# A change to a kernel

A Trainium2 kernel in Tile. Each change is traced through the code before it is run; then its result is given, and at the end why.

## The inputs

From the reference program:

~~~python
D_MODEL = 1024
BATCH = 1
SEQ = 256
DEPTH = 1
GRID_W = 64
CTX_LEN = 256
EPS = 1e-6
S5_WIDTH = D_MODEL
S5_GROUP = 16
S5_GROUPS = S5_WIDTH // S5_GROUP
S5_STATE = 64
S5_DT_MIN = 1e-3
S5_DT_MAX = 1e-1
SSD_WIDTH = 2 * D_MODEL
SSD_HEADDIM = 64
SSD_HEADS = SSD_WIDTH // SSD_HEADDIM
SSD_GROUPS = 8
SSD_HPG = SSD_HEADS // SSD_GROUPS
SSD_STATE = 128
SSD_CONV = 5
SSD_CHUNK = 128
SSD_CONV_DIM = SSD_WIDTH + 2 * SSD_GROUPS * SSD_STATE
SSD_DT_MIN = 1e-3
SSD_DT_MAX = 1e-1
IN_STATE_COLS = S5_WIDTH + SSD_CONV_DIM + 2 * SSD_HEADS
IN_COLS = IN_STATE_COLS + SSD_WIDTH + 2 * D_MODEL
IN_SPLITS = (S5_WIDTH, S5_WIDTH + SSD_CONV_DIM, IN_STATE_COLS, IN_STATE_COLS + SSD_WIDTH, IN_STATE_COLS + SSD_WIDTH + D_MODEL)
N_EXPERTS = 32
TOP_K = 4
D_EXPERT = D_MODEL
SWIGLU_ALPHA = 1.702
SWIGLU_LIMIT = 7.0
MOE_BLOCK = 128
kernel_name = 'hybrid_s5_ssd_moe_dit_block'
~~~

The reference program's inputs, by name, type and shape:

~~~text
x: float32 [1, 256, 1024]
c: float32 [1, 1024]
ctx: float32 [1, 256, 1024]
c_ctx: float32 [1024]
ada_w: float32 [1, 1024, 6144]
ada_b: float32 [1, 6144]
norm_mix_w: float32 [1, 1024]
w_in: float32 [1, 1024, 9280]
s5_lam_re: float32 [1, 2, 64, 64]
s5_lam_im: float32 [1, 2, 64, 64]
s5_log_dt: float32 [1, 2, 64]
s5_b_re: float32 [1, 2, 64, 64, 16]
s5_b_im: float32 [1, 2, 64, 64, 16]
s5_c_re: float32 [1, 2, 64, 16, 64]
s5_c_im: float32 [1, 2, 64, 16, 64]
s5_d: float32 [1, 1024]
s5_glu_w: float32 [1, 1024, 1024]
s5_glu_b: float32 [1, 1024]
ssd_conv_w: float32 [1, 5, 4096]
ssd_conv_b: float32 [1, 4096]
ssd_dt_bias: float32 [1, 2, 32]
ssd_a_log: float32 [1, 2, 32]
ssd_d: float32 [1, 32]
ssd_norm_w: float32 [1, 2048]
w_branch_a: float32 [1, 1024, 1024]
w_branch_b: float32 [1, 2048, 1024]
w_out: float32 [1, 1024, 1024]
norm_ffn_w: float32 [1, 1024]
router_w: float32 [1, 1024, 32]
router_b: float32 [1, 32]
moe_w_gate: float32 [1, 32, 1024, 1024]
moe_b_gate: float32 [1, 32, 1024]
moe_w_up: float32 [1, 32, 1024, 1024]
moe_b_up: float32 [1, 32, 1024]
moe_w_down: float32 [1, 32, 1024, 1024]
moe_b_down: float32 [1, 32, 1024]
final_norm_w: float32 [1024]
~~~

## The kernel

This version passes the check below. Parts that the changes do not touch are left out, as marked.

~~~python
import math
from contextlib import ExitStack
import concourse.bass as bass
import concourse.tile as tile
from concourse import mybir
from concourse.masks import make_identity
F32 = mybir.dt.float32
F32R = mybir.dt.float32r
BF16 = mybir.dt.bfloat16
I32 = mybir.dt.int32
U32 = mybir.dt.uint32
AF = mybir.ActivationFunctionType
ALU = mybir.AluOpType
ET = mybir.EngineType
PSUM = bass.MemoryType.PSUM
DRAM = bass.MemoryType.DRAM
P = 128
D = 1024
KD = D // P
NTOK = 256
EPS = 1e-6
NE = 32
NG = 8
CAP = 64
NBW = 11, 6
NW, NH, NL = 4, 3, 3
LOOK = 2
S5POS = 0, 1, 3, 5
PRIO = dict(gemm=-1, conv=-1, out=0, decay=0, vgen=0, states=0, wgen=0, tables=0, other=-1)
PACE = dict(out=1, decay=1, vgen=1, states=1, wgen=1, tables=1)
NEAR = 100
def bcast(ap, axis, n):
    a = ap.unsqueeze(axis)
    shape = list(a.shape)
    shape[axis] = n
    return a.to_broadcast(shape)
def build(tc, I, out, dbg=None, upto=99):
# ... lines 38 to 42 left out
    const = es.enter_context(tc.tile_pool(name="const", bufs=1))
    dram = es.enter_context(tc.tile_pool(name="dram", bufs=1, space=DRAM))
    ident = const.tile([P, P], F32, name="ident")
    make_identity(nc, ident)
    ones = const.tile([P, P], F32, name="ones")
    pool.memset(ones, 1.0)
    def tri(name, base, cm, step, t=None):
        t = const.tile([P, P], F32, name=name) if t is None else t
        pool.affine_select(out=t, in_=ones, compare_op=ALU.is_ge, fill=0.0, base=base,
                           pattern=[[step, P]], channel_multiplier=cm)
        return t
    triUL = const.tile([P, 2, P], F32, name="triUL")
# ... lines 55 to 58 left out
    epsc = const.tile([P, 1], F32, name="epsc")
    dve.memset(epsc, EPS)
    halfpi = const.tile([P, 1], F32, name="halfpi")
    dve.memset(halfpi, math.pi / 2)
    md = dram.tile([2, 4, 512], F32, name="md")
    def modrow(dst, v):
        act.dma_start(dst, md.rearrange("h j n -> (h j) n")[2 * v:2 * v + 2].rearrange("a n -> (a n)").partition_broadcast(P))
    late = ExitStack()
    L = late.enter_context(tc.tile_pool(name="late", bufs=1))
    W = late.enter_context(tc.tile_pool(name="wstream", bufs=NW))
    H = late.enter_context(tc.tile_pool(name="whi", bufs=NH))
    ps = late.enter_context(tc.tile_pool(name="ps", bufs=1, space=PSUM))
    front = ExitStack()
    F = front.enter_context(tc.tile_pool(name="front", bufs=1, side="right"))
    def mm_ps(name="mm"):
        return ps.tile([P, 512], F32, tag="mm", name=name, bufs=2)
    def aux_ps(name="aux"):
        return ps.tile([P, 512], F32, tag="aux", name=name, bufs=2)
    def s5_ps(name="s5"):
        return ps.tile([P, 512], F32, tag="s5", name=name, bufs=2)
    def y_ps(name="yps"):
        return ps.tile([P, 512], F32, tag=name, name=name, bufs=1)
    cc = F.tile([P, 2, KD], F32, name="cc")
    sp.dma_start(cc, I["ccol"])
    xall = [F.tile([P, D], F32, tag=("R", "et", "rt", "et")[t], name="xall", bufs=1 + t % 2) for t in range(4)]
    for t in range(4):
        act.dma_start(xall[t], (I["xp"], I["ctx"])[t // 2][t % 2 * P:t % 2 * P + P, :])
    s5p = F.tile([P, 3, 64], F32, tag="cv3", name="s5p", bufs=2)
    sp.dma_start(s5p, I["s5p"])
    def param(shape, src, name):
        t = F.tile(shape, F32, name=name)
        pool.dma_start(t, src)
        return t
    adab1 = param([P, 16], I["adab1"], "adab1")
    nmw = param([P, KD], I["nmw"], "nmw")
    wdt = F.tile([P, KD, 64], F32, tag="cv0", name="wdt", bufs=2)
    pool.dma_start(wdt, I["wdt"])
    arow = F.tile([P, 64], F32, tag="cv1", name="arow", bufs=2)
    pool.dma_start(arow, I["alog"].partition_broadcast(P))
    dtb = F.tile([P, 64], F32, tag="cv2", name="dtb", bufs=2)
# ... lines 99 to 105 left out
    s5b = L.tile([P, 2, 64, 16], F32, tag="l8a", name="s5b")
    pool.dma_start(s5b, I["s5b"])
    sil = F.tile([P, 2, KD], F32, name="sil")
    act.activation(sil, cc, AF.Silu)
    scl = F.tile([P, KD, 32], F32, name="scl")
    dve.tensor_copy(scl[:, :, 0:16], bcast(sil[:, 0, :], 2, 16))
    dve.tensor_copy(scl[:, :, 16:32], bcast(sil[:, 1, :], 2, 16))
    ss = F.tile([P, 4], F32, name="ss")
    for t in range(4):
        junk = F.tile([P, D], F32, tag="xw1", name="junk")
        act.activation(junk, xall[t], AF.Square, accum_out=ss[:, t:t + 1])
    rstd = F.tile([P, 4], F32, name="rstd")
# ... lines 118 to 121 left out
    xT = L.tile([P, KD, 512], F32, tag="ybT", name="xT")
# ... lines 123 to 128 left out
    def s5_discretise():
        lr, li, ld = s5p[:, 0, :], s5p[:, 1, :], s5p[:, 2, :]
        n = [0]
        both = F.tile([P, 32, 64], F32, tag="Y", name="s5small")
        E, small = both[:, 0:18].rearrange("p (a k) g -> p a k g", a=2), both[:, 18:32]
        def t():
            n[0] += 1
            return small[:, n[0] - 1, :]
# ... lines 137 to 146 left out
        r8 = F.tile([P, 64], F32, name="r8")
        act.activation(r8, x, AF.Exp, scale=8.0)
        MAGIC = 12582912.0
# ... lines 150 to 164 left out
        mask = F.tile([P, 64], I32, tag="rot", name="s5mask", bufs=2)
# ... lines 166 to 192 left out
        fri = F.tile([P, 2, 64], F32, tag="adab", name="s5f")
# ... lines 194 to 204 left out
        tw = F.tile([P, 4, 64], F32, tag="dg", name="s5tw")
        def cmul(o0, o1, a0, a1, b, nb):
            w = tw[:, :nb, :]
            ar, ai = E[:, 0, a0:a1, :], E[:, 1, a0:a1, :]
            br, bi = bcast(E[:, 0, b, :], 1, nb), bcast(E[:, 1, b, :], 1, nb)
            dve.tensor_mul(w, ai, bi)
            dve.tensor_mul(E[:, 0, o0:o1, :], ar, br)
            dve.tensor_sub(E[:, 0, o0:o1, :], E[:, 0, o0:o1, :], w)
            dve.tensor_mul(w, ai, br)
            dve.tensor_mul(E[:, 1, o0:o1, :], ar, bi)
            dve.tensor_add(E[:, 1, o0:o1, :], E[:, 1, o0:o1, :], w)
# ... lines 216 to 218 left out
        EP = L.tile([P, 2, 9, 64], F32, name="EP")
        pool.tensor_copy(EP[0:64], E[0:64])
        pool.tensor_copy(EP[64:128], E[64:128, :, ::-1, :])
        root = F.tile([P, 2, 64], F32, name="root")
# ... lines 223 to 244 left out
    s5["Bb"] = F.tile([P, 2, 66, 16], F32, name="Bb")
    pool.memset(s5["Bb"][:, :, 64:66, :], 0.0)
    def matvec(pe, dst, wt, c, k):
        for j in range(4):
            pe.matmul(dst[32 * j:32 * j + 32, c * P:(c + 1) * P], scl[:, k], wt[:, j * P:(j + 1) * P], start=(k == 0), stop=(k == KD - 1))
    def ada_tile(n):
        n %= NW + NH + NL
        if n < NW:
            return W.tile([P, 512], F32, tag="w", name="ada")
        return H.tile([P, 512], F32, tag="hl"[n >= NW + NH], name="ada", bufs=NH if n < NW + NH else NL)
    uh = [L.tile([P, 4, 512], F32R, tag=f"uh{i}", name=f"uh{i}") for i in range(2)]
    ul = [L.tile([P, 4, 512], F32R, tag=f"ul{i}", name=f"ul{i}") for i in range(2)]
    modc = F.tile([P, 2, 2, KD], F32, name="modc")
    sc1 = F.tile([P, 2, KD], F32, name="sc1")
    m1, m1t = aux_ps(), aux_ps()
    for c in range(4):
# ... lines 261 to 264 left out
        r1 = F.tile([P, P], F32, tag="us", name="r1")
# ... lines 266 to 268 left out
        dve.tensor_tensor(modc[:, :, :, k2], m1t[:, c * P:(c + 1) * P].rearrange("p (s k w r) -> p w s k r", s=2, k=2, w=2)[:, :, :, :, 0],
                          bcast(adab1.rearrange("p (s k) -> p s k", s=2)[:, :, k2], 1, 2), op=ALU.add)
        dve.scalar_tensor_tensor(sc1[:, :, k2], modc[:, :, 1, k2], 1.0, bcast(nmw[:, k2], 1, 2), op0=ALU.add, op1=ALU.mult)
        for k in (2 * c, 2 * c + 1):
            h_, l_ = uh[k // 4][:, k % 4], ul[k // 4][:, k % 4]
            for wh in range(2):
                o = slice(wh * 256, wh * 256 + 256)
                a, b = sc1[:, wh, k:k + 1], modc[:, wh, 0, k:k + 1]
                act.activation(h_[:, o], xT[:, k, o], AF.Identity, scale=a, bias=b)
                dve.tensor_scalar(xT[:, k, o], xT[:, k, o], a, b, op0=ALU.mult, op1=ALU.add)
            dve.tensor_tensor(l_, xT[:, k], h_.bitcast(F32), op=ALU.subtract)
    def mm3(out, a, b, first, last):
        pe.matmul(out, a[0], b[0], start=first, stop=False)
        pe.matmul(out, a[0], b[1], start=False, stop=False)
        pe.matmul(out, a[1], b[0], start=False, stop=last)
    def split(src, lo):
        w = W.tile([P, 512], F32, tag="w", name="w")
        sp.dma_start(w, src)
        hi = H.tile([P, 512], F32R, tag="h", name="hi")
        act.copy(hi, w)
        low = H.tile([P, 512], F32R, tag="l", name="low", bufs=NL)
        lo.tensor_tensor(low, w, hi.bitcast(F32), op=ALU.subtract)
        return hi, low
    U_dram = [dram.tile([P, 8, 64], F32, name=f"U{ct}") for ct in range(8)]
    def column(src, x, n, lo):
        pt = mm_ps()
        nk = src.shape[1]
        for k in range(nk):
            kk = k % 4
            if kk == 0:
                w = split(src[:, k:k + 4].rearrange("p k c -> p (k c)"), lo)
            mm3(pt[:, 0:n], [a[:, kk * P:(kk + 1) * P] for a in w], x(k), k == 0, k == nk - 1)
        return pt
    def ux(n):
        return lambda k: (uh[k // 4][:, k % 4, 0:n], ul[k // 4][:, k % 4, 0:n])
    id16 = F.tile([P, 16], F32, name="id16")
# ... lines 305 to 307 left out
    def ssd_dt():
        act.activation(arow, arow, AF.Exp)
        wdh = H.tile([P, KD, 64], F32R, tag="h", name="wdh")
        act.copy(wdh, wdt)
        wdl = H.tile([P, KD, 64], F32R, tag="l", name="wdl", bufs=NL)
# ... lines 313 to 316 left out
        dtr = F.tile([64, 512], F32, tag="Ut", name="dtr")
# ... lines 318 to 322 left out
        dtt = F.tile([P, 4, 4, 64], F32, tag="et", name="dtt", bufs=2)
        dtt = [dtt[:, i] for i in range(4)] + [F.tile([P, 4, 64], F32, tag="xtok", name="dtq")]
        def tt():
            n[0] += 1
            return dtt[n[0]]
# ... lines 328 to 340 left out
        dt = F.tile([P, 4, 64], F32, tag="dg", name="dt")
        dve.scalar_tensor_tensor(dt, q, 2.0, x, op0=ALU.mult, op1=ALU.add)
        dtA = F.tile([P, 4, 64], F32, tag="Cn", name="dtA")
# ... lines 344 to 351 left out
        arows = F.tile([64, 256], F32, tag="us", name="arows")
        act.copy(arows, pr[0:64, 0:256])
        acd = dram.tile([64, 256], F32, name="acd")
        act.dma_start(acd, arows)
        lnd = F.tile([P, 2, 64], F32, name="lnd")
        act.activation(lnd, dt[:, 0:2], AF.Ln)
        acs = F.tile([P, 2, 64], F32, name="acs")
# ... lines 359 to 370 left out
        wend = F.tile([P, 8, 32], F32, name="wend")
# ... lines 372 to 375 left out
    ybT = L.tile([P, 16, 256], F32, tag="ybT", name="ybT")
    gate = {}
    def mixers():
        plan = Plan(nc)
        pe, dve, act, pool, sp = plan.pe, plan.dve, plan.act, plan.pool, plan.sp
        tile_, mark, slot = plan.tile, plan.mark, plan.slot
# ... lines 382 to 384 left out
        def add(kind, src, n, *who):
            cols.append((kind, src, n, who))
# ... lines 387 to 398 left out
        def gemm():
            blocks = [(i, k) for i, c in enumerate(cols) for k in range(0, KD, 4)]
            seq, raw, cut = blocks, {}, {}
            def load(b):
                raw[b] = tile_(W, [P, 512], F32, "w", NW)
                i, k = b
                sp.dma_start(raw[b], cols[i][1][:, k:k + 4].rearrange("p k c -> p (k c)"))
            def parts_of(b):
                w = raw.pop(b)
                yield "act", w, slot("h", NH)
                hi = tile_(H, [P, 512], F32R, "h", NH)
                act.copy(hi, w)
                lo = dve if plan.clock["dve"] + 600 < plan.clock["pool"] + 1200 else pool
                yield lo.name, hi, slot("l", NL)
                low = tile_(H, [P, 512], F32R, "l", NL)
                lo.tensor_tensor(low, w, hi.bitcast(F32), op=ALU.subtract)
                cut[b] = hi, low
            for b in seq[:NW]:
                yield "sp",
                load(b)
            for b in seq[:LOOK]:
                yield from parts_of(b)
            for n, b in enumerate(seq):
                if n + LOOK < len(seq):
                    yield from parts_of(seq[n + LOOK])
                i, k = b
                kind, src, w_, who = cols[i]
                if k == 0:
                    if i >= 2:
                        yield "pe", ("free", i - 2)
                    acc[i] = tile_(ps, [P, 512], F32, "mm", 2, True)
                pt = acc[i][:, 0:w_]
                yield "pe", cut[b][0], cut[b][1]
                w = cut.pop(b)
                for kk in range(4):
                    a = [x[:, kk * P:(kk + 1) * P] for x in w]
                    x = ux(w_)(k + kk)
                    pe.matmul(pt, a[0], x[0], start=(k + kk == 0), stop=False)
                    pe.matmul(pt, a[0], x[1], start=False, stop=False)
                    pe.matmul(pt, a[1], x[0], start=False, stop=(k + kk == KD - 1))
                if k:
                    mark(("col", i))
                plan.at("gemm", n / len(seq))
                if n + NW < len(seq):
                    yield "sp", slot("w", NW)
                    load(seq[n + NW])
        def take(*who):
            i = where[who]
            return i, acc[i], ("col", i)
        def modulations():
            sums = tile_(L, [P, 4, 512], F32, "l8a")
            ring = [sums[:, 0:2], tile_(F, [P, 2, 512], F32, "Toe")]
            for n in range(33):
# ... lines 452 to 460 left out
                if n % 16 == 0:
                    m2 = tile_(ps, [P, 512], F32, "y5", 1, True)
                yield "pe", ("loaded", n)
                for kk in range(2):
# ... lines 465 to 477 left out
        def sigmoids():
            for v in range(2):
                n = 4 - 2 * v
                tags = [(F, "et")] * 2 if v == 0 else [(L, "xl")] * 2 + [(L, "mb")] * 2
                for m in range(8):
                    yield "act", ("col", where["gate", v, m]), ("out", NG - 1), AF.Sigmoid
                    if m % n == 0:
                        t_ = tile_(tags[m // n][0], [P, n, 256], F32, tags[m // n][1], 2)
                    i, pt, _ = take("gate", v, m)
                    gate[v, m] = t_[:, m % n]
                    act.activation(gate[v, m], pt[:, 0:256], AF.Sigmoid)
                    mark(("free", i))
        def inputs():
            for ct in range(8):
# ... lines 492 to 501 left out
                mark(("U", ct))
        def outer(dst, a, b, negate, name):
            shape = list(dst.shape[2:])
            t1 = tile_(F, [P] + shape, F32, name, 1)
            ee, cc_ = [bcast(x, 3, shape[2]) for x in a], [bcast(x, 2, shape[1]) for x in b]
            dve.tensor_mul(t1, ee[1], cc_[1])
            yield "dve",
            dve.tensor_mul(dst[:, 0], ee[0], cc_[0])
            yield "dve",
            dve.tensor_sub(dst[:, 0], dst[:, 0], t1)
            yield "dve",
            t2 = tile_(F, [P] + shape, F32, name, 1)
            dve.tensor_mul(t2, ee[1], cc_[0])
            yield "dve",
            dve.tensor_mul(dst[:, 1], ee[0], cc_[1])
            yield "dve",
            if negate:
                dve.scalar_tensor_tensor(dst[:, 1], dst[:, 1], -1.0, t2, op0=ALU.mult, op1=ALU.subtract)
            else:
                dve.tensor_add(dst[:, 1], dst[:, 1], t2)
        Vs, Ss = {}, {}
        ys = []
        def vgen():
            for n in range(16):
                g0 = 4 * n
                plan.at("vgen", n / 16)
                if n:
                    yield "dve", ("turned", n - 1)
                V = tile_(F, [P, 2, 4, 16, 8], F32, "V", 1)
                yield "dve",
                yield from outer(V, [Bb[:, ri, g0:g0 + 4, :] for ri in range(2)],
                                 [EP[:, ri, 7::-1, g0:g0 + 4].rearrange("p t g -> p g t") for ri in range(2)], False, "vtv")
                Vs[n] = V
                mark(("V", n))
        tabs = {}
        def tables():
            for qt in range(4):
# ... lines 539 to 541 left out
                T = tile_(F, [P, 2, 16, 34], F32, "T")
                R = tile_(F, [P, 16, 64], F32, "R")
# ... lines 544 to 566 left out
        def states():
            for qt in range(4):
                yield "dve", ("T", qt)
                T, R = tabs.pop(qt)
                Y = tile_(F, [P, 2, 16, 64], F32, "Y")
                for b in range(4):
# ... lines 573 to 581 left out
                    for gp in range(2):
                        yield "pe", ("V", n), slot("s5", 1)
                        pt = tile_(ps, [P, 512], F32, "s5", 1, True)
                        for gg in range(2):
                            for ri in range(2):
# ... lines 587 to 592 left out
                    yield "pe", vT[1], Ut, slot("s5", 1)
                    pst = tile_(ps, [P, 512], F32, "s5", 1, True)
                    for gg in range(4):
                        for ri in range(2):
                            for h in range(2):
                                pe.matmul(pst[64 * h:64 * h + 64, (gg * 2 + ri) * 64:(gg * 2 + ri + 1) * 64],
                                          vT[gg // 2][:, gg % 2, ri, 64 * h:64 * h + 64],
                                          Ut[:, (g0 + gg) % 8].rearrange("p (s c) -> p s c", s=2)[:, :, ::1 - 2 * h], start=True, stop=True)
                    pv = pst.rearrange("p (g r c) -> p r g c", g=4, r=2)
                    gs = slice(gl, gl + 4)
                    for seg in range(2):
                        cs = slice(32 * seg, 32 * seg + 32)
                        tt = []
                        for i in range(2):
                            yield "dve", pst
                            tt.append(tile_(F, [P, 2, 4, 32], F32, "rot", 2))
                            by = T[:, i, gs, 33:1:-1] if seg == 0 else T[:, i, gs, 1:33]
# ... lines 610 to 619 left out
                S = tile_(L, [P, 2, 16, 32], F32, "l4a")
# ... lines 621 to 633 left out
        def outputs():
            for qt in range(4):
# ... lines 636 to 645 left out
                sd = dram.tile([16, 4, 4, 240], F32, name=f"strip{qt}")
                Wts = {}
                def gen(b):
                    plan.at("wgen", (4 * qt + b) / 16)
                    Wt = Wts[b] = tile_(F, [P, 2, 4, 8, 16], F32, "Wt", 2)
                    yield "dve",
                    yield from outer(Wt, [EP[:, ri, 1:9, 16 * qt:16 * qt + 16].rearrange("p t (j b) -> p b j t", b=4)[:, b]
                                          for ri in range(2)], [Ct[:, b, ri] for ri in range(2)], True, "vtw")
                    yield "pe", Wt
                    pb = tile_(ps, [P, 512], F32, "w5", 1, True)
                    for j in range(4):
                        g = qt * 16 + 4 * j + b
# ... lines 658 to 663 left out
                    yield "pe", slot("w5", 1)
                    pf = tile_(ps, [P, 512], F32, "w5", 1, True)
                    for part in range(2):
                        for j in range(4):
# ... lines 668 to 681 left out
                def apply(b):
                    yield "pe", ("S", qt)
                    for ri in range(2):
                        for j in range(4):
                            pe.matmul(yb[32 * j:32 * j + 32, b * P:(b + 1) * P], Ss[qt][:, ri, 4 * j + b],
                                      Wts[b][:, ri, j].rearrange("p t h -> p (t h)"),
                                      start=(b == 0 and ri == 0), stop=False, skip_group_check=True)
                yield from gen(0)
                yield from gen(1)
                if qt == 0:
                    yield "pe", ("ada", 1)
                    ys.append(tile_(L, [P, 8, 256], F32, "l8a"))
                yb = tile_(ps, [P, 512], F32, "y5", 1, True)
                yield from apply(0)
                yield from gen(2)
# ... lines 697 to 719 left out
                yield "pe", yc
                pt = tile_(ps, [P, 512], F32, "w5", 1, True)
                for t in range(8):
                    for r_ in range(2):
# ... lines 724 to 751 left out
        def gates_z():
            for g in range(NG):
                for i in range(2):
                    yield ("act", ("col", where["ssd", g, 4 + i]), AF.Silu) + ((("out", g - 2),) if g > 1 else ())
                    if i == 0:
                        zt = cv[g, 4] = tile_(F, [P, 2, 256], F32, "zt", 2)
                    c, pt, _ = take("ssd", g, 4 + i)
                    act.activation(zt[:, i, :], pt[:, 0:256], AF.Silu)
                    mark(("free", c))
                mark(("z", g))
# ... lines 762 to 783 left out
        def aux():
            return tile_(ps, [P, 512], F32, "aux", 2, True)
        def ssd():
            for g in range(NG):
                plan.at("out", g / NG)
                h4 = slice(4 * g, 4 * g + 4)
                def scale(dst, src, i):
                    dve.tensor_tensor(dst.rearrange("p a (h c) -> p a h c", h=4), src.rearrange("p a (h c) -> p a h c", h=4),
                                      bcast(wend[:, i:i + 2, h4], 3, 64), op=ALU.mult)
                def tokens(s_):
                    px = aux()
                    for c_ in range(2):
                        for i in range(2):
                            pe.transpose(px[:, c_ * 256 + i * P:c_ * 256 + (i + 1) * P], cv[g, i][:, s_, c_ * P:(c_ + 1) * P], ident)
                    return px.rearrange("p (c x) -> p c x", c=2)
# ... lines 799 to 806 left out
                BT = cv[g, 2]
# ... lines 808 to 814 left out
                CT = cv[g, 3]
# ... lines 816 to 844 left out
                dve.tensor_add(pv[:, :, 1], pv[:, :, 1], pL.rearrange("p (d c) -> p d c", d=2))
                py = tile_(ps, [P, 512], F32, "yps", 1, True)
                for d_ in range(2):
                    yield "dve", ("dec", 2 * g + d_), cbm
# ... lines 849 to 853 left out
                    for m_ in range(2):
                        yield "pe", et, rt, pv
                        for i in range(2):
                            for c_ in range(2):
                                cl = slice(c_ * P, (c_ + 1) * P)
                                for hh in range(2):
# ... lines 860 to 862 left out
                                    else:
                                        lhs, rhs = pv[:, d_, (c_ if d_ == 0 else 1 - c_), 64 * h:64 * h + 64], rt[:, h, cl]
                                    pe.matmul(py[64 * hh:64 * hh + 64, i * 256 + c_ * P:i * 256 + (c_ + 1) * P], lhs, rhs,
                                              start=(d_ == 0 and m_ == 0 and i == 0 and c_ == 0), stop=(d_ == 1 and m_ == 1),
                                              skip_group_check=True)
                    mark(("used", 2 * g + d_))
                yield "dve", py
                yv = tile_(L, [P, 2, 256], F32, "mb", 2)
                for i in range(2):
                    dve.scalar_tensor_tensor(yv[:, i], cv[g, i][:, 0], ssdd[:, 2 * g + i:2 * g + i + 1], py[:, i * 256:(i + 1) * 256],
                                             op0=ALU.mult, op1=ALU.add)
                yield "dve", ("z", g)
# ... lines 875 to 921 left out
    def parts(name, tags, src):
        if len(tags) > 1:
            h_, l_ = (L.tile([P, 8, 256], F32R, tag=tags[i], name=name + "hl"[i]) for i in range(2))
        else:
            both = L.tile([P, 2, 8, 256], F32R, tag=tags[0], name=name)
            h_, l_ = both[:, 0], both[:, 1]
        for i in range(4):
            o = slice(2 * i, 2 * i + 2)
            act.copy(h_[:, o], src[:, o])
            dve.tensor_tensor(l_[:, o], src[:, o], h_[:, o].bitcast(F32), op=ALU.subtract)
        return lambda k: (h_[:, k], l_[:, k])
    yx = parts("y", ("uh0", "uh1"), yT)
    yah = L.tile([P, 8, 256], F32R, tag="ul0", name="yah")
    yal = L.tile([P, 8, 256], F32R, tag="ul1", name="yal")
    for m in range(8):
        pt = column(I["glu"][m], yx, 256, lo_late)
        sg = F.tile([P, 256], F32, tag=("us", "Ut")[m % 2], name="sg")
# ... lines 939 to 942 left out
    mT = L.tile([P, 8, 256], F32, tag="l8a", name="mT")
# ... lines 944 to 949 left out
    keep = es.enter_context(tc.tile_pool(name="keep", bufs=1, side="right", reuse_waits="tile"))
    h2 = keep.tile([P, 2, D], F32, name="h2")
    bst = [keep.tile([96, D], BF16, name=f"bst{i}") for i in range(3)]
    oneh = keep.tile([96, NE], BF16, name="oneh")
    for s_ in range(3):
        dve.tensor_copy(oneh[32 * s_:32 * s_ + 32, :], ident[32 * s_:32 * s_ + 32, 32 * s_:32 * s_ + 32])
    for i in range(3):
        bt = L.tile([96, D], F32, tag="bt", name="mbias")
# ... lines 958 to 966 left out
    BW = es.enter_context(tc.tile_pool(name="moew", bufs=NBW[0], side="right", reuse_waits="tile"))
# ... lines 968 to 975 left out
    gm = L.tile([P, D], F32, tag="l4a", name="gm")
    modrow(gm, 0)
    for h in range(4):
        wt = [split(I["wo"][h][:, 2 * i:2 * i + 2].rearrange("p k c -> p (k c)"), lo_late) for i in range(4)]
        hs = slice(256 * h, 256 * h + 256)
        xlat = L.tile([P, 2, 256], F32, tag="xl", name="xlat", bufs=2)
# ... lines 982 to 992 left out
    M = es.enter_context(tc.tile_pool(name="moe", bufs=1, reuse_waits="tile"))
    experts.more = es.enter_context(tc.tile_pool(name="moew2", bufs=NBW[1], reuse_waits="tile"))
    moe(tc, I, out, dbg, M, BW, ident, ones, triUs, epsc, modrow, h2, oneh, bst, experts)
    es.close()
LOG = None
class Plan:
    SETS = {AF.Silu: 1, AF.Exp: 2, AF.Sqrt: 3, AF.Sigmoid: 4, AF.Gelu_apprx_tanh: 5}
    def __init__(self, nc):
        self.clock = dict.fromkeys(("pe", "dve", "act", "pool", "sp", "dma"), 0.0)
        self.ready, self.used, self.slots, self.psum = {}, {}, {}, set()
        self.last, self.table, self.streams, self.writer, self.pos = 0.0, 0, [], {}, {}
        self.pe, self.dve, self.act, self.pool, self.sp = (
            Planned(self, name, eng) for name, eng in
            (("pe", nc.tensor), ("dve", nc.vector), ("act", nc.scalar), ("pool", nc.gpsimd), ("sp", nc.sync)))
    def tile(self, pool, shape, dt, tag, bufs=1, psum=False):
        t = pool.tile(shape, dt, tag=tag, name=tag, bufs=bufs)
        self.ready[t.name] = self.slot(tag, bufs)
        self.slots.setdefault(tag, []).append(t.name)
        if psum:
            self.psum.add(t.name)
        return t
    def slot(self, tag, bufs):
        of = self.slots.get(tag, [])
        return self.used.get(of[-bufs], 0.0) if len(of) >= bufs else 0.0
    def mark(self, name):
        self.ready[name] = self.last
    def add(self, stream, prio):
        self.streams.append((prio, stream))
# ... lines 1021 to 1036 left out
        live = []
# ... lines 1038 to 1050 left out
    def at(self, name, fraction):
        self.pos[name] = fraction
    def rank(self, e):
        name = e[0]
        return PRIO[name] + PACE.get(name, 0) * (self.pos.get(name, 0) - self.pos.get("gemm", 0))
def key(x):
    return getattr(x, "tensor", x).name
class Planned:
    def __init__(self, plan, name, eng):
        self.plan, self.name, self.eng = plan, name, eng
    def __getattr__(self, op):
        fn, plan, name = getattr(self.eng, op), self.plan, self.name
        def call(*args, **kw):
# ... lines 1064 to 1078 left out
            plan.writer[key(out)] = name if op != "dma_start" else None
            plan.last = end
            r = fn(*args, **kw)
            if LOG is not None: LOG.append((name, start, end, op, key(out), r))
# ... lines 1083 to 1106 left out
def rms_rows(nc, pl, src, epsc, name):
    T = src.shape[1]
    ss = pl.tile([P, T], F32, name=name + "ss")
    for t in range(T):
        junk = pl.tile([P, D], F32, tag="xe", name=name + "junk", bufs=2)
        nc.scalar.activation(junk, src[:, t], AF.Square, accum_out=ss[:, t:t + 1])
    nc.scalar.activation(ss, ss, AF.Sqrt, scale=1.0 / D, bias=epsc)
    nc.vector.reciprocal(ss, ss)
    return ss
class Shared:
    def __init__(self, M, pst):
        self.M, self.pst, self.got = M, pst, {}
    def sb(self, tag, cols, bufs=1, dt=F32):
        if tag not in self.got:
            self.got[tag] = self.M.tile([P, cols], dt, tag=tag, name=tag, bufs=bufs)
        return self.got[tag]
    def ps(self, key, tag, bufs):
        if key not in self.got:
            self.got[key] = self.pst(tag, bufs)
        return self.got[key]
def moe(tc, I, out, dbg, M, BW, ident, ones, triUs, epsc, modrow, h2, oneh, bst, load):
# ... lines 1128 to 1130 left out
    ps = es.enter_context(tc.tile_pool(name="moeps", bufs=1, space=PSUM, reuse_waits="tile"))
    def pst(tag, bufs):
        return ps.tile([P, 512], F32, tag=tag, name="p_" + tag, bufs=bufs)
    nfw = M.tile([P, D], F32, tag="ye", name="nfw", bufs=1)
    act.dma_start(nfw, I["nfw"].partition_broadcast(P))
    wsc = M.tile([P, D], F32, tag="gf", name="wsc", bufs=1)
    modrow(wsc, 2)
    dve.scalar_tensor_tensor(wsc, wsc, 1.0, nfw, op0=ALU.add, op1=ALU.mult)
    shf = M.tile([P, D], F32, tag="ye", name="shf", bufs=1)
    modrow(shf, 1)
    r = rms_rows(nc, M, h2, epsc, "f")
    xf = load.more.tile([P, 2, D], F32, tag="w", name="xf")
    xh = M.tile([P, 2, D], F32R, tag="xh", name="xh")
    xl = M.tile([P, 2, D], F32R, name="xl")
# ... lines 1145 to 1148 left out
    rw = M.tile([P, KD, NE], F32, tag="oST", name="rw")
    act.dma_start(rw, I["rw"])
    rb = M.tile([P, NE], F32, name="rb")
    act.dma_start(rb, I["rb"].partition_broadcast(P))
    xfT = []
    for k in range(0, KD, 2):
        pt = pst("gu", 2)
        for kk in range(2):
            for t in range(2):
                pe.transpose(pt[:, kk * 256 + t * P:kk * 256 + (t + 1) * P], xf[:, t, (k + kk) * P:(k + kk + 1) * P], ident)
        if k % 4 == 0:
            xfT.append(M.tile([P, 4, 256], F32, tag="xe", name="xfT", bufs=2))
        act.copy(xfT[k // 4][:, k % 4:k % 4 + 2].rearrange("p k t -> p (k t)"), pt)
    plT = pst("t", 2)
    for k in range(KD):
        pe.matmul(plT[0:NE, 0:256], rw[:, k], xfT[k // 4][:, k % 4], start=(k == 0), stop=(k == KD - 1))
    lgT = M.tile([NE, 256], F32, tag="oSg", name="lgT")
    act.copy(lgT, plT[0:NE, 0:256])
    pl = pst("t", 2)
    for t in range(2):
        pe.transpose(pl[:, t * NE:(t + 1) * NE], lgT[:, t * P:(t + 1) * P], ident[0:NE, 0:NE])
    lg = M.tile([P, 2, NE], F32, name="lg")
    dve.tensor_tensor(lg, pl[:, 0:2 * NE].rearrange("p (t e) -> p t e", t=2), bcast(rb, 1, 2), op=ALU.add)
    dbg("lg", lg)
    for t in range(2):
        act.copy(xh[:, t], xf[:, t])
        pool.tensor_tensor(xl[:, t], xf[:, t], xh[:, t].bitcast(F32), op=ALU.subtract)
    iot = M.tile([P, NTOK], F32, name="iot")
    pool.iota(iot, pattern=[[1, NTOK]], base=0, channel_multiplier=0, allow_small_or_imprecise_dtypes=True)
    v8 = M.tile([P, 2, 8], F32, name="v8")
    i8 = M.tile([P, 2, 8], U32, name="i8")
    i8f = M.tile([P, 2, 8], F32, name="i8f")
    ge = M.tile([P, 2, 4], F32, name="ge")
    nm = M.tile([P, 2], F32, name="nm")
    sm = M.tile([P, 2], F32, name="sm")
    gate = M.tile([P, 2, NE], F32, name="gate")
    sel = M.tile([P, 2, NE], F32, name="sel")
    for t in range(2):
        dve.max(v8[:, t], lg[:, t])
        dve.max_index(i8[:, t], v8[:, t], lg[:, t])
    dve.tensor_copy(i8f, i8)
    dve.tensor_scalar(nm, v8[:, :, 0], -1.0, None, op0=ALU.mult)
    oh = M.tile([P, 2, 4, NE], F32, tag="oxu", name="oh")
    dve.tensor_tensor(oh, bcast(bcast(iot[:, 0:NE], 1, 4), 1, 2), bcast(i8f[:, :, 0:4], 3, NE), op=ALU.is_equal)
    dve.tensor_add(sel, oh[:, :, 0], oh[:, :, 1])
    dve.tensor_add(gate, oh[:, :, 2], oh[:, :, 3])
    dve.tensor_add(sel, sel, gate)
    for t in range(2):
        act.activation(ge[:, t], v8[:, t, 0:4], AF.Exp, bias=nm[:, t:t + 1], accum_out=sm[:, t:t + 1])
    dve.reciprocal(sm, sm)
    pr = pst("t", 2)
    pe.matmul(pr[:, 0:NE], triUs, sel[:, 0], start=True, stop=True)
    pe.matmul(pr[:, NE:2 * NE], triUs, sel[:, 1], start=True, stop=False)
    pe.matmul(pr[:, NE:2 * NE], ones, sel[:, 0], start=False, stop=True)
    pe.matmul(pr[:, 2 * NE:3 * NE], ones, sel[:, 0], start=True, stop=False)
    pe.matmul(pr[:, 2 * NE:3 * NE], ones, sel[:, 1], start=False, stop=True)
    posm = M.tile([P, 2, NE], F32, name="posm")
    dve.scalar_tensor_tensor(posm.rearrange("p t e -> p (t e)"), pr[:, 0:2 * NE], 1.0, sel.rearrange("p t e -> p (t e)"),
                             op0=ALU.add, op1=ALU.mult)
    dve.tensor_scalar(posm, posm, 1.0, None, op0=ALU.subtract)
    pos3 = M.tile([P, 2, NE // 2, 3], F32, name="pos3")
    pv = posm.rearrange("p t (q j) -> p t q j", j=2)
    dve.tensor_copy(pos3[:, :, :, 0:2], pv)
    dve.tensor_copy(pos3[:, :, :, 2:3], pv[:, :, :, 0:1])
    for t in range(2):
        dve.tensor_scalar(ge[:, t], ge[:, t], sm[:, t:t + 1], None, op0=ALU.mult)
    dve.tensor_tensor(oh, oh, bcast(ge, 3, NE), op=ALU.mult)
    dve.tensor_add(oh[:, :, 0], oh[:, :, 0], oh[:, :, 1])
    dve.tensor_add(oh[:, :, 2], oh[:, :, 2], oh[:, :, 3])
    dve.tensor_add(gate, oh[:, :, 0], oh[:, :, 2])
    cnt = M.tile([1, NE], I32, name="cnt")
    dve.tensor_copy(cnt, pr[0:1, 2 * NE:3 * NE])
    dbg("posm", posm)
    dbg("gate", gate)
    gf = M.tile([P, D], F32, tag="gf", name="gf")
    modrow(gf, 3)
    wts = load.wts
    def gemm(dst, e, i, lhs, c):
        nq = P // c
        n = D // nq
        for q in range(nq):
            pe.matmul(dst[c * q:c * q + c, 0:n], oneh[:, e:e + 1].to_broadcast([96, c]), bst[i][:, n * q:n * q + n],
                      start=True, stop=False)
        for k in range(KD):
            for q in range(nq):
                w, o = wts[e, i, (k * D + n * q) // load.unit], (k * D + n * q) % load.unit
                pe.matmul(dst[c * q:c * q + c, 0:n], lhs(k), w[:, o:o + n], start=False, stop=(k == KD - 1))
    def swiglu(pg, pu, g_, s_, u_):
        dve.tensor_scalar(g_, pg, 7.0, None, op0=ALU.min)
        sg = act.activation(s_, g_, AF.Sigmoid, scale=1.702)
        dve.tensor_scalar(u_, pu, -7.0, 7.0, op0=ALU.max, op1=ALU.min)
        dve.scalar_tensor_tensor(u_, u_, 1.0, g_, op0=ALU.add, op1=ALU.mult)
        return sg, dve.tensor_mul(u_, u_, s_)
    class Pair:
        def __init__(self, e0):
            self.e0 = e0
            S = self.S = M.tile([P, 2, 3, CAP], F32R, tag="S", name="S", bufs=2)
            dve.tensor_tensor(S, bcast(bcast(iot[:, 0:CAP], 1, 3), 1, 2), bcast(pos3[:, :, e0 // 2], 3, CAP), op=ALU.is_equal)
            self.Xe = M.tile([P, KD, P], F32, tag="xe", name="xe", bufs=2)
            for k0 in range(0, KD, 4):
                pt = pst("t", 2)
                for k in range(4):
                    n = 0
                    for t in range(2):
                        for x in (xh, xl):
                            pe.matmul(pt[:, k * P:(k + 1) * P], x[:, t, (k0 + k) * P:(k0 + k + 1) * P],
                                      S[:, t, 0:2].rearrange("p j s -> p (j s)"), start=(n == 0), stop=(n == 3))
                            n += 1
                act.copy(self.Xe[:, k0:k0 + 4].rearrange("p k s -> p (k s)"), pt)
        def slots(self):
            S, e0 = self.S.bitcast(F32), self.e0
            pt = pst("t", 2)
            for o in range(2):
                for t in range(2):
                    pe.transpose(pt[:, (2 * o + t) * P:(2 * o + t + 1) * P], S[:, t, o:o + 2].rearrange("p j s -> p (j s)"), ident)
            self.ST = M.tile([P, 2, 2, P], F32, tag="ST", name="ST", bufs=1)
            act.copy(self.ST.rearrange("p o t c -> p (o t c)"), pt)
            pg = pst("t", 2)
            for o in range(2):
                for t in range(2):
                    pe.matmul(pg[:, 2 * o:2 * o + 2], S[:, t, o:o + 2].rearrange("p j s -> p (j s)"), gate[:, t, e0:e0 + 2],
                              start=(t == 0), stop=(t == 1))
            self.gs = M.tile([P, 2, 2], F32, tag="gs", name="gs", bufs=2)
            dve.tensor_copy(self.gs.rearrange("p o j -> p (o j)"), pg[:, 0:4])
            self.y = M.tile([P, 2, 512], F32, tag="ye", name="ye")
        def inner(self, j):
            e = self.e0 + j
            pg, pu = pst("gu", 2), pst("gu", 2)
            def xe(k):
                return self.Xe[:, k, j * CAP:(j + 1) * CAP]
            gemm(pg, e, 0, xe, CAP)
            gemm(pu, e, 1, xe, CAP)
            g_, s_, u_ = (M.tile([P, 512], F32, tag=n, name=n) for n in ("ag", "as", "au"))
            self.u = u_
            return swiglu(pg, pu, g_, s_, u_)
        def outer(self, j):
            e = self.e0 + j
            u_ = self.u
            pa = pst("t", 2)
            for q in range(4):
                pe.transpose(pa[:, q * P:(q + 1) * P], u_[:, q * P:(q + 1) * P], ident)
            aT = M.tile([P, 4, 2, CAP], F32, tag="aT", name="aT")
            act.copy(aT.rearrange("p a b s -> p (a b s)"), pa)
            if j == 0:
                self.slots()
            py = pst("y", 2)
            for q in range(2):
                pe.matmul(py[64 * q:64 * q + 64], oneh[:, e:e + 1].to_broadcast([96, CAP]), bst[2][:, 512 * (q ^ j):512 * (q ^ j) + 512],
                          start=True, stop=False)
            for k in range(KD):
                for q in range(2):
                    c = k * D + 512 * (q ^ j)
                    pe.matmul(py[64 * q:64 * q + 64], aT[:, k % 4, k // 4], wts[e, 2, c // load.unit][:, c % load.unit:c % load.unit + 512],
                              start=False, stop=(k == KD - 1))
            for nh in range(2):
                rows = slice(64 * (nh ^ j), 64 * (nh ^ j) + 64)
                dve.scalar_tensor_tensor(self.y[rows, nh], py[rows], self.gs[rows, nh, j:j + 1], gf[rows, 512 * nh:512 * nh + 512],
                                         op0=ALU.mult, op1=ALU.mult)
        def scatter(self, t):
            for nh in range(2):
                pc = pst("sc", 2)
                pe.matmul(pc, self.ST[:, nh, t], self.y[:, nh], start=True, stop=True)
                ya = h2[:, t, 512 * nh:512 * nh + 512]
                dve.tensor_add(ya, ya, pc)
    def extra_in(e, base, c, T):
        nq = P // c
        n = D // nq
        nb = n // P
        S = T.sb("oS", 128).rearrange("p (t s) -> p t s", t=2)[:, :, 0:c]
        Sg = T.sb("oSg", 256).rearrange("p (t q s) -> p t q s", t=2, q=nq)
        i_ = iot[:, base:base + c]
        for t in range(2):
            dve.tensor_scalar(S[:, t], i_, posm[:, t, e:e + 1], None, op0=ALU.is_equal)
        for t in range(2):
            dve.tensor_scalar(Sg[:, t], bcast(i_, 1, nq), posm[:, t, e:e + 1], gate[:, t, e:e + 1], op0=ALU.is_equal, op1=ALU.mult)
        pt = T.ps("t0", "t", 2)
        m = 0
        for t in range(2):
            for x in (xh, xl):
                for q in range(nq):
                    pe.matmul(pt[c * q:c * q + c, 0:n], S[:, t], x.bitcast(F32)[:, t, n * q:n * q + n], start=(m == 0), stop=(m == 3))
                m += 1
        xt = T.sb("oaT", 512)[:, 0:n]
        act.copy(xt, pt[:, 0:n])
        pt = T.ps("t1", "t", 2)
        for b in range(nb):
            pe.transpose(pt[:, b * P:(b + 1) * P], xt[:, b * P:(b + 1) * P], ident)
        xu = T.sb("oxu", 512)[:, 0:n]
        act.copy(xu, pt[:, 0:n])
        Xe = xu.rearrange("p (b q s) -> p b q s", b=nb, q=nq)
        pg, pu = T.ps("g", "gu", 2), T.ps("u", "gu", 2)
        gemm(pg, e, 0, lambda k: Xe[:, k % nb, k // nb], c)
        gemm(pu, e, 1, lambda k: Xe[:, k % nb, k // nb], c)
        pt = T.ps("t0", "t", 2)
        for t in range(2):
            pe.transpose(pt[:, t * P:(t + 1) * P], Sg[:, t].rearrange("p q s -> p (q s)"), ident)
        ST = T.sb("oST", 256)
        act.copy(ST, pt[:, 0:256])
        g_, s_ = (T.sb(nm_, 512)[:, 0:n] for nm_ in ("ag", "as"))
        swiglu(pg[:, 0:n], pu[:, 0:n], g_, s_, xu)
    def extra_out(e, c, T, after=()):
        nq = P // c
        n = D // nq
        nb = n // P
        ST, u_ = T.sb("oST", 256), T.sb("oxu", 512)
        pa = T.ps("t1", "t", 2)
        for b in range(nb):
            pe.transpose(pa[:, b * P:(b + 1) * P], u_[:, b * P:(b + 1) * P], ident)
        aT = T.sb("oaT", 512)[:, 0:n]
        first = [act.copy(aT, pa[:, 0:n])]
        aT = aT.rearrange("p (b q s) -> p b q s", b=nb, q=nq)
        py = T.ps("t0", "t", 2)
        gemm(py, e, 2, lambda k: aT[:, k % nb, k // nb], c)
        ys = u_[:, 0:n]
        for q in range(nq):
            o = slice(c * q, c * q + c)
            first.append(dve.tensor_mul(ys[o], py[o, 0:n], gf[o, n * q:n * q + n]))
        for a, b in zip(first, after):
            tc.add_manual_dep(a.ins, b.ins.name, mybir.DependencyInfo(mybir.DependencyClass.NoSync, mybir.DependencyReason.DATA), reason="order")
        per = 512 // n
        banks = [T.ps(*b, 2) for b in (("sc0", "sc"), ("sc1", "sc"), ("t1", "t"), ("t0", "t"))]
        for t0 in range(0, 2, per):
            for t in range(t0, t0 + per):
                for q in range(nq):
                    o = slice(c * q, c * q + c)
                    pe.matmul(banks[t0 * nq + q][:, (t - t0) * n:(t - t0 + 1) * n], ST[o, t * P:(t + 1) * P], ys[o], start=True, stop=True)
            for q in range(nq):
                ya = h2[:, t0:t0 + per, n * q:n * q + n]
                dve.tensor_add(ya, ya, banks[t0 * nq + q].rearrange("p (t n) -> p t n", t=per))
    engs = [ET.PE, ET.Activation, ET.DVE]
    def overflow(e, n, rest, T):
        if not rest:
            return
        base, c = rest[0]
        with tc.If(n > base):
            overflow(e, n, rest[1:], T)
            extra_in(e, base, c, T)
            if base > CAP:
                extra_out(e, c, T)
    pair = Pair(0)
    last = None
    for e in range(NE):
        load.until(e + 1, sum(NBW))
        n = nc.values_load(cnt[0:1, e:e + 1], engines=engs, min_val=0, max_val=NTOK)
        T = Shared(M, pst)
        overflow(e, n, [(CAP, 32), (96, 32), (128, 64), (192, 64)], T)
        after = pair.inner(e % 2)
        with tc.If(n > CAP):
            extra_out(e, 32, T, after)
        if e % 2 == 0 and last:
            for t in range(2):
                last.scatter(t)
        if e % 2 and e + 1 < NE:
            last, pair = pair, Pair(e + 1)
            last.outer(1)
        else:
            pair.outer(e % 2)
    ss = M.tile([P, 2], F32, name="oss")
    act.activation(ss, epsc.to_broadcast([P, 2]), AF.Sqrt)
    fnw = M.tile([P, D], F32, tag="xe", name="fnw", bufs=2)
    act.dma_start(fnw, I["fnw"].partition_broadcast(P))
    for t in range(2):
        pair.scatter(t)
        junk = M.tile([P, D], F32, tag="xe", name="junk", bufs=2)
        act.activation(junk, h2[:, t], AF.Square, accum_out=ss[:, t:t + 1])
        act.activation(ss[:, t:t + 1], ss[:, t:t + 1], AF.Sqrt, scale=1.0 / D, bias=epsc)
        dve.reciprocal(ss[:, t:t + 1], ss[:, t:t + 1])
        dve.scalar_tensor_tensor(h2[:, t], h2[:, t], ss[:, t:t + 1], fnw, op0=ALU.mult, op1=ALU.mult)
        sp.dma_start(out[t * P:(t + 1) * P, :], h2[:, t])
    es.close()
class Loads:
    def __init__(self, nc, I, BW, unit):
        self.nc, self.I, self.BW, self.unit = nc, I, BW, unit
        self.wts, self.n = {}, 0
        self.per = KD * D // unit
        self.order = [(e, i, u) for e in range(NE) for i in range(3) for u in range(self.per)]
    def until(self, e, ahead):
        while self.n < min(3 * self.per * (e - 1) + ahead, len(self.order)):
            e_, i, u = self.order[self.n]
            self.n += 1
            pool = self.BW if (self.n - 1) % sum(NBW) < NBW[0] else self.more
            w = pool.tile([P, self.unit], F32, tag="w", name="mw")
            src = self.I[("mg", "mu", "md")[i]][e_].rearrange("p k n -> p (k n)")
            self.nc.sync.dma_start(w, src[:, u * self.unit:(u + 1) * self.unit])
            self.wts[e_, i, u] = w
def layout(inp):
    import numpy as np
    def c(a):
        return np.ascontiguousarray(a)
    A = {}
    x = np.asarray(inp["x"])[0]
    A["xp"] = c(x.reshape(4, 64, D).transpose(1, 0, 2).reshape(NTOK, D))
    A["ctx"] = c(np.asarray(inp["ctx"])[0])
    cv, ccv = np.asarray(inp["c"])[0], np.asarray(inp["c_ctx"])
    A["ccol"] = c(np.stack([cv.reshape(KD, P).T, ccv.reshape(KD, P).T], axis=1))
    aw = np.asarray(inp["ada_w"])[0].reshape(KD, P, 6 * D)
    A["ada1"] = c(aw[:, :, 0:2048].reshape(KD, P, 2, 4, 2, P).transpose(3, 1, 0, 2, 4, 5).reshape(4, P, KD, 4, P))
    A["ada2"] = c(aw[:, :, 2048:].reshape(KD, P, 2, 4, 4, P).transpose(2, 4, 1, 0, 3, 5))
    ab = np.asarray(inp["ada_b"])[0]
    A["adab1"] = c(ab[:2048].reshape(16, P).T)
    A["adab2"] = c(ab[2048:].reshape(2, 4, 512))
    A["nmw"] = c(np.asarray(inp["norm_mix_w"])[0].reshape(KD, P).T)
    wi = np.asarray(inp["w_in"])[0].reshape(KD, P, -1)
    def tiles(cols):
        return wi[:, :, cols].reshape(KD, P, -1, P).transpose(2, 1, 0, 3)
    t_s5 = tiles(slice(0, 1024))
    A["ws5"] = c(t_s5)
    t_x, t_b, t_c = tiles(slice(1024, 3072)), tiles(slice(3072, 4096)), tiles(slice(4096, 5120))
    A["wdt"] = c(wi[:, :, 5120:5184].transpose(1, 0, 2))
    t_z = tiles(slice(5184, 7232))
    A["wg"] = c(np.stack([np.stack([t_x[2 * g], t_x[2 * g + 1], t_b[g], t_c[g], t_z[2 * g], t_z[2 * g + 1]])
                          for g in range(NG)]))
    A["wgate"] = c(tiles(slice(7232, 9280)).reshape(2, 8, P, KD, P))
    s = {k: np.asarray(inp["s5_" + k])[0] for k in
         ("lam_re", "lam_im", "log_dt", "b_re", "b_im", "c_re", "c_im", "d", "glu_w", "glu_b")}
    def q(a):
        return a.transpose(0, 2, 1).reshape(P, 64)
    A["s5p"] = c(np.stack([q(s["lam_re"]), q(s["lam_im"]), np.repeat(s["log_dt"], 64, axis=0)], axis=1))
    A["s5b"] = c(np.stack([s[k].transpose(0, 2, 1, 3).reshape(P, 64, 16) for k in ("b_re", "b_im")], axis=1))
    A["s5c"] = c(np.stack([s[k].transpose(0, 3, 1, 2).reshape(P, 4, 2, 2, 4, 16) for k in ("c_re", "c_im")], axis=1)
                 .transpose(0, 2, 5, 1, 3, 4, 6).reshape(P, 4, 4, 2, 4, 16))
    d4 = s["d"].reshape(4, 2, 2, 4, 16).transpose(1, 2, 4, 0, 3).reshape(4, 16, 16)
    A["s5d"] = c(np.concatenate([d4, d4], axis=1).reshape(P, 16))
    A["cw"] = c(np.asarray(inp["ssd_conv_w"])[0].T.reshape(32, P, 5).transpose(1, 0, 2))
    A["cb"] = c(np.asarray(inp["ssd_conv_b"])[0].reshape(32, P).T)
    A["dtb"] = c(np.asarray(inp["ssd_dt_bias"])[0].reshape(64))
    A["alog"] = c(np.asarray(inp["ssd_a_log"])[0].reshape(64))
    A["ssdd"] = c(np.repeat(np.asarray(inp["ssd_d"])[0], 64).reshape(16, P).T)
    A["ssdn"] = c(np.asarray(inp["ssd_norm_w"])[0].reshape(16, P).T)
    def wtile(w, nk, cols):
        return c(w.reshape(nk, P, -1, cols).transpose(2, 1, 0, 3))
    A["glu"] = wtile(s["glu_w"], KD, 128)
    A["glub"] = c(s["glu_b"].reshape(KD, P).T)
    A["wa"] = wtile(np.asarray(inp["w_branch_a"])[0], KD, 128)
    A["wb"] = wtile(np.asarray(inp["w_branch_b"])[0], 16, 128)
    A["wo"] = wtile(np.asarray(inp["w_out"])[0], KD, 256)
    A["nfw"] = c(np.asarray(inp["norm_ffn_w"])[0])
    A["fnw"] = c(np.asarray(inp["final_norm_w"]))
    A["rw"] = c(np.asarray(inp["router_w"])[0].reshape(KD, P, NE).transpose(1, 0, 2))
    A["rb"] = c(np.asarray(inp["router_b"])[0])
    for n, k in (("mg", "moe_w_gate"), ("mu", "moe_w_up"), ("md", "moe_w_down")):
        A[n] = c(np.asarray(inp[k])[0].reshape(NE, KD, P, D).transpose(0, 2, 1, 3))
    A["mb"] = c(np.stack([np.asarray(inp[k])[0] for k in ("moe_b_gate", "moe_b_up", "moe_b_down")]))
    return A
def kernel(**inputs):
    import numpy as np
    import concourse.bacc as bacc
    from concourse.bass_utils import run_bass_kernel_spmd
    arrays = {"in_" + k: v for k, v in layout(inputs).items()}
    nc = bacc.Bacc("TRN2", target_bir_lowering=False, num_devices=1)
    I = {k[3:]: nc.dram_tensor(k, v.shape, mybir.dt.from_np(v.dtype), kind="ExternalInput").ap()
         for k, v in arrays.items()}
    out = nc.dram_tensor("out", (NTOK, D), F32, kind="ExternalOutput").ap()
    with tile.TileContext(nc) as tc:
        build(tc, I, out)
    r = run_bass_kernel_spmd(nc, [arrays], core_ids=[0])
    o = r.results[0]["out"]
    return np.ascontiguousarray(o.reshape(64, 4, D).transpose(1, 0, 2)).reshape(1, NTOK, D)
~~~

## The check

Each version is built for the chip and then run in the instruction-level simulator with its race detector on. The run must end, and the outputs must be finite and agree with the reference within bounds. A version can fail by a data race, a semaphore race, a deadlock, NaN or inf, wrong values, a read of memory that it has not written, or a refusal by the build. The simulator fills memory that was never written with NaN and refuses most reads of bytes that still belong to an earlier tile. Tile gives a tile its slot at its first write; tiles of one tag take their slots in the order in which the code first writes them, while other ready work may be reordered; a deadlock over slots is found when the kernel is built.

## Change 1, to the kernel above

~~~diff
--- before.py
+++ after.py
@@ -1393,16 +1393,15 @@
         T = Shared(M, pst)
         overflow(e, n, [(CAP, 32), (96, 32), (128, 64), (192, 64)], T)
         after = pair.inner(e % 2)
-        with tc.If(n > CAP):
-            extra_out(e, 32, T, after)
+        this = pair
         if e % 2 == 0 and last:
             for t in range(2):
                 last.scatter(t)
         if e % 2 and e + 1 < NE:
             last, pair = pair, Pair(e + 1)
-            last.outer(1)
-        else:
-            pair.outer(e % 2)
+        with tc.If(n > CAP):
+            extra_out(e, 32, T, after)
+        this.outer(e % 2)
     ss = M.tile([P, 2], F32, name="oss")
     act.activation(ss, epsc.to_broadcast([P, 2]), AF.Sqrt)
     fnw = M.tile([P, D], F32, tag="xe", name="fnw", bufs=2)
~~~

### Trace

1. Hunk, in order.
 - The `with tc.If(n > CAP): extra_out(e, 32, T, after)` after `pair.inner` is removed.
 - `this = pair` is added.
 - `scatter` (tag "sc", buffer `h2`) now precedes `extra_out`.
 - `Pair(e + 1)` (tags "S", "xe", PSUM "t") now precedes `extra_out`.
 - The If returns below them. Its tiles are `oST`, `oxu`, `oaT`, cached PSUM `t0`/`t1`, and new `sc0`/`sc1`.
 - `this.outer(e % 2)` replaces both `outer` calls.

2. Names, by trip.
 - e=0: `last` is None, so there is no scatter. `this` is Pair(0), and `this.outer(0)` matches `pair.outer(0)`.
 - e=1: `this` is Pair(0), then `last, pair = pair, Pair(2)`. `this.outer(1)` is the old `last.outer(1)`.
 - e=2: `last.scatter` covers Pair(0), then `this` is Pair(2).
 - e=31: `e + 1 < NE` is false, so `this` is `pair`; `outer(1)` runs, then the final scatter.
 - Every outer acts on the same object as before.

3. Does `extra_out` still get its own expert's data? `T`, `e` and `after` are rebound only at the next trip. `oST`, `oxu` and `oaT` are written by `extra_in` of the same trip. Pair writes "S" and "xe", scatter writes PSUM and `h2`, and `inner` writes "ag", "as", "au". None of these shares a tag with the three carried buffers, so `u_` and `ST` survive. `n` is loaded once per trip and still tested within it.

4. Weights: `wts[e, 2, ...]` is read by `extra_out` and by `outer`. Both stay ahead of the next `load.until(e + 2, ...)` in the code. `Pair` reads no weights, so the weight tiles' lifetimes gain no new crossing.

5. `h2`, even trips: the four scatter adds now precede the `extra_out` add on the same bytes. Both are `dve.tensor_add(ya, ya, ...)`, and Tile tracks the write-then-read. The sum differs only in fp32 order.

6. "sc", even trips, two slots. Scatter writes four tiles, so slots rotate twice; then `sc0` and `sc1` need the last two back. Could the If hold its engines while a scatter add outside it is still pending? The If's `h2` adds depend on every one of those scatter adds, and each add is the last reader of its bank. As the If is one unit, those adds come before it, so both slots are free.

7. "t", odd trips, two slots. `extra_in` takes both through `T.ps("t0", "t", 2)` and `T.ps("t1", "t", 2)`. `extra_out` fetches the same cached tiles, so neither is released until the If has run. `Pair(e + 1)` now sits between, with `pt = pst("t", 2)` for k0=0 and k0=4. At e=1 its first matmul into `pt` has no slot: both belong to T of expert 1. Is this a cycle?

8. The chain: Pair's first "t" write waits for release of `t0` or `t1`; release waits for the If; what does the If wait for? It reads `oxu`, `oST`, `ident`, `gf`, `oneh`, `bst[2]`, weights and `h2`. It writes `t0`, `t1`, `oaT`, `sc0`, `sc1`. Its manual edges name the Sigmoid and the multiply of `inner`. None is written by Pair(2), whose "S", "xe" and "t" tiles are unread there. The graph has no cycle.

9. An order exists: If first, then Pair's matmuls. It keeps tag order too, since `t0` and `t1` were first written in `extra_in`, ahead of Pair's tiles; `extra_out` makes no new "t" tile. It needs the If, as one unit, to be taken ahead of stalled code. The `add_manual_dep(..., reason="order")` edges in `extra_out` exist to hold the If's first ACT and DVE instructions behind `inner`, which would be needless were an If fixed in code order. A ready If can therefore move up. If it could not, PE would stall for ever at Pair's first matmul and the build would report it.

10. `outer`: at even e its "t" tiles follow the If as before; at odd e they follow Pair's two and now the If. "ye" and "ST" (one slot each) are still remade in `outer(0)` after `last.scatter`.

11. Weighing: values, buffers and banks agree, and no access is left unordered. The riskiest place is Pair's "t" tile requested while `t0` and `t1` are live. It closes by `T.ps` returning tiles that already have slots, with no input of the If coming from Pair. The forecast is a pass by a narrow margin, with a slot deadlock at build as the alternative.

Verdict before the run: it passes the check (chance of passing: 52 in 100).

### Result

The version deadlocked.

~~~text
DeadlockException: Deadlock detected!
Tile S_12858 (needed by I-12859, InstTensorTensor from kernel.py::1246) is waiting for a slot of tag 'S' (without tag= or offset=, a tile's tag is its name) of pool 'moe' (bufs=2); all of that tag's slots are held by S_10182, S_11520.
Tile p_y_12285 (needed by I-12286, InstMatmult from kernel.py::1296) is waiting for a slot of tag 'y' of pool 'moeps' (bufs=2); all of that tag's slots are held by p_y_10947, p_y_11622.
Tile p_sc_10857 (needed by I-10858, InstMatmult from kernel.py::1310) is waiting for a slot of tag 'sc' of pool 'moeps' (bufs=2); all of that tag's slots are held by p_sc_10443, p_sc_10444.
Tile p_t_10925 (needed by I-10926, InstMatmult from kernel.py::1289) is waiting for a slot of tag 't' of pool 'moeps' (bufs=2); all of that tag's slots are held by p_t_10351, p_t_10362.
Tile mw_10984 (needed by I-10985, InstDMACopy from kernel.py::1431) is waiting for a slot of tag 'w' of pool 'moew2' (bufs=6); all of that tag's slots are held by mw_10311, mw_10313, mw_10976, mw_10978, mw_10980, mw_10982.
Tile mw_10988 (needed by I-10989, InstDMACopy from kernel.py::1431) is waiting for a slot of tag 'w' of pool 'moew' (bufs=11); all of that tag's slots are held by mw_10315, mw_10317, mw_10319, mw_10321, mw_10323, mw_10325, mw_10327, mw_10968, mw_10970, mw_10972, mw_10974.
If the tiles on a line above must be live at the same time, raise bufs= for their tag or give some of them another tag.
  line 1501, in kernel: with tile.TileContext(nc) as tc:
~~~

## Trying a fix

The first scatter, at e=2, cannot write `p_sc_10857`: both "sc" slots belong to `p_sc_10443` and `p_sc_10444`. Those are `sc0` and `sc1`, first written by the `extra_out` inside `overflow` and cached in `T`, so they live until the later If calls `extra_out` again. Moving that If below `last.scatter(t)` closes a cycle: scatter waits for the If to release the banks, while the If's `h2` adds wait for scatter's adds. `p_t_10925`, `S_12858` and the others queue behind it. A repair can give scatter banks that the If does not hold. `g` and `u` are used only in `extra_in`, and `inner` frees its "gu" banks after `swiglu`. Taking "gu" in `scatter` keeps the hoist and adds no PSUM.

~~~diff
--- before.py
+++ after.py
@@ -1307,5 +1307,5 @@
         def scatter(self, t):
             for nh in range(2):
-                pc = pst("sc", 2)
+                pc = pst("gu", 2)
                 pe.matmul(pc, self.ST[:, nh, t], self.y[:, nh], start=True, stop=True)
                 ya = h2[:, t, 512 * nh:512 * nh + 512]
~~~

Scatter now waits only for `swiglu` of the same trip to read `pg` and `pu`; its adds then let the If run and release `sc0`, `sc1`, `t0` and `t1`. The PSUM total stays at eight banks. The remaining risk is the odd-trip "t" wait of `Pair(e + 1)`, where the If must move ahead; the listed tiles stall first at e=2, so e=1 evidently got through. Scatter's sharing of "gu" follows code order and should add no cycle. Chance of passing: 84 in 100.

The patched version passed the check.

The run confirms that freeing "sc" from scatter ends the deadlock, and that `Pair(e + 1)` may precede the If; it was not run on a chip. The patch cures the fault and keeps both moves, but gives up scatter's separate banks: "gu" writes of the next trip now follow scatter's adds. The forecast's "waits only for `swiglu`" is false: four scatter tiles share two slots, so the last two also wait for scatter's own adds.

## Why change 1 failed

The deciding rule is that a slot is held until its tile's last access; the message names the tiles that hold the slots, and `T.ps` returns the cached tile on every later call. A tile first written in `overflow` and used again in the final `extra_out` therefore spans whatever is placed between them and is forced by a dependency ahead of that last use.

Before the change only `inner` stood between, and it takes no "sc" tile. The If came before scatter, so its `h2` adds waited for none of scatter's adds: the If could run and release both slots, and scatter's `h2` adds followed in the same order.

On a chip. The build stops while the instructions are being ordered, so no program exists and nothing reaches a chip.

The trace in hindsight. Step 6 went wrong: "Scatter writes four tiles, so slots rotate twice; then `sc0` and `sc1` need the last two back." It assumed that `sc0` and `sc1` are first written in the final If; step 1 already called them "new". The printed `[(CAP, 32), (96, 32), (128, 64), (192, 64)]` has three bases above `CAP` = 64, and for those `overflow` calls `extra_out`. Step 7 applied the right test, cached tiles live across inserted code, but only to "t" and only to odd trips.

Step 5 had the `h2` order, and step 6 joined it to the slots with the wrong holders. Step 9's idea that the If moves up cannot help on even trips, where `h2` binds it behind scatter. Step 11's "buffers and banks agree" inherits step 6's error.

Step 8 leaves `oxu` and `h2` out of what the If writes; Pair touches neither, so its answer for odd trips stands. The risk that step 11 named, Pair's "t" tile behind `t0` and `t1`, is not what the message lists: its waiting "t" tile is in `outer`. The patched version keeps that order of code and passes, so steps 8 and 9 hold for the Pair case.

To carry over. When code is moved between two uses of a cached tile, find the first write of every cached key, nested branches included, and ask whether the moved code needs a slot of that tag that the cached tiles hold, while a dependency of any kind, on data or on another slot, forces their last use behind it.
